# A change to a kernel

A Trainium2 kernel in Tile. Each change is traced through the code before it is run; then its result is given, and at the end why.

## The inputs

From the reference program:

~~~python
D_MODEL = 1024
BATCH = 1
SEQ = 1024
DEPTH = 1
CHUNK = 64
Q_BLOCK = 128
CONV_WIDTH = D_MODEL // 2
CONV_K = 3
DA_HEADS = 4
DA_HEAD_DIM = 64
DA_V_DIM = 2 * DA_HEAD_DIM
DA_QK_WIDTH = 2 * DA_HEADS * DA_HEAD_DIM
DA_V_WIDTH = DA_HEADS * DA_V_DIM
D_FF = 2816
ROPE_THETA = 10000.0
NORM_EPS = 1e-6
LAMBDA_STD = 0.1
IN_SPLITS = [CONV_WIDTH, CONV_WIDTH, CONV_WIDTH, DA_QK_WIDTH, DA_QK_WIDTH, DA_V_WIDTH, D_MODEL, D_MODEL]
IN_WIDTH = sum(IN_SPLITS)
kernel_name = "hybrid_conv_diffattn_macaron_block"
_drawn_inputs = setup_inputs
def setup_inputs(seed: int = 0) -> dict:
    key = jax.random.key(seed)
    ks = jax.random.split(key, 24)
    f32 = jnp.float32
    def w(k, shape, fan_in):
        return jax.random.normal(k, shape, f32) * (fan_in ** -0.5)
    def gain(k, shape):
        return 1.0 + 0.02 * jax.random.normal(k, shape, f32)
    L = DEPTH
    return {
        "x": jax.random.normal(ks[0], (BATCH, SEQ, D_MODEL), f32),
        "norm_ffn1": gain(ks[1], (L, D_MODEL)),
        "ffn1_gate": w(ks[2], (L, D_MODEL, D_FF), D_MODEL),
        "ffn1_up": w(ks[3], (L, D_MODEL, D_FF), D_MODEL),
        "ffn1_down": w(ks[4], (L, D_FF, D_MODEL), D_FF),
        "norm_mix": gain(ks[5], (L, D_MODEL)),
        "w_in": w(ks[6], (L, D_MODEL, IN_WIDTH), D_MODEL),
        "b_gate": 0.01 * jax.random.normal(ks[7], (L, 2 * D_MODEL), f32),
        "conv_w": w(ks[8], (L, CONV_K, CONV_WIDTH), CONV_K),
        "w_conv_out": w(ks[9], (L, CONV_WIDTH, D_MODEL), CONV_WIDTH),
        "lambda_q1": LAMBDA_STD * jax.random.normal(ks[10], (L, DA_HEAD_DIM), f32),
        "lambda_k1": LAMBDA_STD * jax.random.normal(ks[11], (L, DA_HEAD_DIM), f32),
        "lambda_q2": LAMBDA_STD * jax.random.normal(ks[12], (L, DA_HEAD_DIM), f32),
        "lambda_k2": LAMBDA_STD * jax.random.normal(ks[13], (L, DA_HEAD_DIM), f32),
        "subln_g": gain(ks[14], (L, DA_V_DIM)),
        "w_attn_out": w(ks[15], (L, DA_V_WIDTH, D_MODEL), DA_V_WIDTH),
        "w_o": w(ks[16], (L, D_MODEL, D_MODEL), D_MODEL),
        "norm_ffn2": gain(ks[17], (L, D_MODEL)),
        "ffn2_gate": w(ks[18], (L, D_MODEL, D_FF), D_MODEL),
        "ffn2_up": w(ks[19], (L, D_MODEL, D_FF), D_MODEL),
        "ffn2_down": w(ks[20], (L, D_FF, D_MODEL), D_FF),
        "norm_final": gain(ks[21], (D_MODEL,)),
    }
def setup_inputs(seed=0):
    import zlib
    import numpy as np
    out = dict(_drawn_inputs(seed))
    spreads = {}
    factors = {'norm_ffn1': 4.77,
     'b_gate': 26.346,
     'lambda_q1': 200.0,
     'subln_g': 41.768,
     'norm_ffn2': 21.657,
     'norm_final': 20.915,
     'lambda_q2': 43.28,
     'lambda_k2': 8.0}
    for name, (base, spread) in spreads.items():
        noise = np.random.default_rng([zlib.crc32(name.encode()), seed]).standard_normal(out[name].shape)
        drawn = base * np.exp(spread * noise) if base else spread * noise
        out[name] = __import__('jax').numpy.asarray(drawn.astype(out[name].dtype))
    for name, factor in factors.items():
        out[name] = (out[name] * factor).astype(out[name].dtype)
    return out
~~~

## The kernel

This version passes the check below. Parts that the changes do not touch are left out, as marked.

~~~python
import math
from collections import deque
from contextlib import ExitStack
import numpy as np
import concourse.bass as bass
import concourse.tile as tile
from concourse import mybir
from concourse._compat import with_exitstack
from concourse.masks import make_identity
F32 = mybir.dt.float32
F32R = mybir.dt.float32r
AF = mybir.ActivationFunctionType
ALU = mybir.AluOpType
AX = mybir.AxisListType
P = 128
SEQ = 1024
TH = 512
D = 1024
DFF = 2816
NFP = DFF // 256
NWP = 20
EPS = 1e-6
HEADS = 4
LAM_INIT = 0.8 - 0.6 * math.exp(-0.3 * 0)
NEG_BIG = -1.5e38
C_G1, C_GM, C_G2, C_GF = 0, 8, 16, 24
C_BG = 32
C_CW = 48
C_SUB = 60
C_N = 61
ORDER = (2, 1, 7, 6, 4, 5, 3)
A_STEPS = {7: (((0, 0), (0, 0), (1, 0), -1),), 6: (((0, 0), (1, 1), (0, 0), -1),), 5: (((1, 0), (1, 0), (1, 1), 1),)}
A_POST = {6: (((0, 1), (0, 1), (0, 0), -1),)}
A_USE = {1: (0, 0), 2: (0, 1), 3: (0, 1), 4: (1, 1), 5: (1, 0), 6: (0, 0), 7: (0, 0)}
B_STEPS = {7: (((0, 1), (1, 1), (0, 1), -1),), 6: (((0, 0), (0, 1), (0, 0), 1),),
           4: (((1, 0), (1, 0), (0, 0), -1),), 5: (((0, 0), (1, 1), (0, 0), -1),)}
B_USE = {1: (0, 0), 2: (1, 0), 3: (1, 1), 4: (1, 0), 5: (0, 0), 6: (0, 0), 7: (0, 1), 9: (0, 1)}
CHAIN = {2: "z", 1: "x", 7: "w", 6: "x", 4: "w", 5: "x", 3: "x"}
HEADS_OF = (2, 1, 7)
TAKES = {2: (0, 0), 1: (0, 0), 7: (1, 1), 6: (1, 0), 4: (1, 0), 5: (1, 1), 3: (0, 1)}
LAST = {(0, 0): 1, (1, 0): 4, (1, 1): 5, (0, 1): 3}
A_FIRST = {2: (0, 1), 1: (0, 0), 7: (1, 0), 6: (1, 1)}
C_FIRST = {2: (0, 0), 7: (1, 1), 6: (1, 0), 3: (0, 1)}
PLAIN = {(0, 0): 1, (1, 0): 2, (0, 1): 9, (1, 1): 3}
class Operands:
    def __init__(self, k):
        self.k = k
        self.made = {}
        self.left = {}
    def plan(self, i):
        if i in self.left or i in self.made:
            return
        self.left[i] = deque()
        def first():
            self.left[i].extend(self.tiles(i))
        self.left[i].append(None)
        def step():
            l = self.left[i]
            if not l:
                return
            if l[0] is None:
                l.popleft()
                first()
            l.popleft()()
        for _ in range(self.pieces(i)):
            self.k.bg.append(step)
    def get(self, i):
        if i not in self.left and i not in self.made:
            self.plan(i)
        l = self.left[i]
        if l and l[0] is None:
            l.popleft()
            l.extend(self.tiles(i))
        while l:
            l.popleft()()
        return self.made[i]
class Blocks(Operands):
    def __init__(self, k, nk):
        super().__init__(k)
        self.nk = nk
        self.q = [[None, None], [None, None]]
    def pieces(self, i):
        return self.nk
    def tiles(self, i):
        k = self.k
        hi, lo = self.made[i] = (k.t("Q", [P, self.nk, TH], F32R), k.t("Q", [P, self.nk, TH], F32R))
        def one(c):
            for dst, a, b, sign in B_STEPS.get(i, ()):
                d, a, b = (self.q[x][t][:, c, :] for x, t in (dst, a, b))
                k.tt(d, a, b, ALU.add if sign > 0 else ALU.subtract)
            x, t = B_USE[i]
            k.split(self.q[x][t][:, c, :], hi[:, c], lo[:, c], key="b")
        return [lambda c=c: one(c) for c in range(self.nk)]
class Stream(Operands):
    def __init__(self, k, src, chunks):
        super().__init__(k)
        self.src, self.chunks = src, chunks
        self.raw = {}
    def load(self, x):
        i, c = x
        j0, j1 = self.chunks[c]
        r = self.raw[x] = self.k.t("Q", [P, j1 - j0, TH], F32R)
        self.k.nc.sync.dma_start(r.bitcast(F32), self.src[i][:, j0:j1, :])
    def spans(self, x):
        j0, j1 = self.chunks[x[1]]
        return [slice(a, min(a + 2, j1 - j0)) for a in range(0, j1 - j0, 2)]
    def pieces(self, x):
        return len(self.spans(x))
    def tiles(self, x):
        k = self.k
        lo = self.raw.pop(x)
        hi = k.t("Q", list(lo.shape), F32R)
        self.made[x] = hi, lo
        return [lambda s=s: k.split(lo[:, s].bitcast(F32), hi[:, s], lo[:, s], key="b") for s in self.spans(x)]
class K:
    BUFS = {"Q": 19, "A": 4, "F": 4, "C": 10}
    AHEAD = 4
    BG = 4
    HP = 400
    def __init__(self, ctx, tc, io):
        self.tc = tc
        self.nc = tc.nc
        self.io = io
        self.n = 0
        ep = lambda **kw: ctx.enter_context(tc.tile_pool(**kw))
        self.sb = ep(name="sb", bufs=1)
        self.psum = ep(name="psum", bufs=1, space=bass.MemoryType.PSUM)
        self.dram = ep(name="dram", bufs=1, space=bass.MemoryType.DRAM)
        self.acc = {}
        self.queue = deque()
        self.bg = deque()
        self.rot = self.na = 0
        self.halves = deque()
        self.fixed = False
    def t(self, tag, shape, dtype=F32, bufs=None):
        self.n += 1
        return self.sb.tile(shape, dtype, tag=tag, name=f"{tag}_{self.n}", bufs=bufs or self.BUFS.get(tag, 1))
    def C(self, dtype=F32):
        return self.t("C", [P, TH], dtype)
    PS_BUFS = {"ps": 1, "sc": 2, "ot": 1, "at": 2}
    def ps(self, tag="ps"):
        self.n += 1
        w = SEQ if tag == "sc" else TH
        return self.psum.tile([P, w], F32, tag=tag, name=f"{tag}_{self.n}", bufs=self.PS_BUFS[tag])
    def psd(self):
        kind = ("sc", "at", "sc", "ps", "half", "ot", "half", "at")[self.rot % 8]
        self.rot += 1
        if kind == "half":
            return self.halves.popleft()
        r = self.ps(kind)
        if kind == "sc":
            self.halves.append(r[:, TH:])
            return r[:, :TH]
        return r
    def dt(self, name, shape):
        return self.dram.tile(shape, F32, tag=name, name=name)
    def submit(self, prep, run):
        self.queue.append((run, prep()))
        if len(self.queue) > self.AHEAD:
            self.step()
    def step(self):
        run, a = self.queue.popleft()
        run(a)
    def flush(self):
        while self.queue:
            self.step()
        self.rot, self.halves = 0, deque()
    def background(self, n=None):
        for _ in range(min(len(self.bg), n or self.BG)):
            self.bg.popleft()()
    def share(self, key, frac):
        a = self.acc.get(key, 0.0) + frac
        hit = a >= 1.0 - 1e-9
        self.acc[key] = a - 1.0 if hit else a
        return hit
    def tt(self, out, a, b, op, pool=0.0, key="tt"):
        e = self.nc.gpsimd if self.share(key, pool) else self.nc.vector
        e.tensor_tensor(out, a, b, op)
    def split(self, src, hi, lo, hi_act=1.0, lo_pool=0.0, key="s"):
        if self.share(key + "h", hi_act):
            self.nc.scalar.copy(hi, src)
        else:
            self.nc.vector.tensor_copy(hi, src)
        self.tt(lo, src, hi.bitcast(F32), ALU.subtract, lo_pool, key + "l")
    def a_sums(self, steps, get):
        for dst, a, b, sign in steps:
            self.tt(get(*dst), get(*a), get(*b), ALU.add if sign > 0 else ALU.subtract)
    def make_a(self, i, get, nk):
        self.na += 1
        o = self.t("AF"[self.na % 2], [P, 2, nk, P], F32R)
        self.split(get(*A_USE[i]), o[:, 0], o[:, 1], key="a")
        return o
    def mm3(self, ps, a, b, nk, first=True):
        hi, lo = b
        mm = lambda *x, **kw: self.nc.tensor.matmul(*x, skip_group_check=True, **kw)
        for k in range(nk):
            mm(ps, a[:, 0, k], hi[:, k], start=first and k == 0, stop=False)
            mm(ps, a[:, 0, k], lo[:, k], start=False, stop=False)
            mm(ps, a[:, 1, k], hi[:, k], start=False, stop=k == nk - 1)
    def load_raw(self, src):
        r = self.t("Q", [P, 2, 8, P])
        self.nc.sync.dma_start(r, src)
        return r
    def pair_jobs(self, raw, B, done, single=None):
        nc = self.nc
        C, bank = {}, {}
        def job(n, i):
            def prep():
                get = lambda o, k: raw[:, o, 4 * k : 4 * k + 4, :]
                self.a_sums(A_STEPS.get(i, ()), get)
                a = self.make_a(i, get, 4)
                self.a_sums(A_POST.get(i, ()), get)
                return a
            def run(a):
                b = B.get(i)
                if i in HEADS_OF:
                    bank[CHAIN[i]] = self.psd()
                ps = bank[CHAIN[i]]
                self.mm3(ps, a, b, 4, i in HEADS_OF)
                if n + 1 < len(ORDER):
                    B.plan(ORDER[n + 1])
                self.background()
                o, t = TAKES[i]
                if (o, t) not in C and LAST[o, t] == i and single is not None:
                    single(o, t, ps)
                    return
                if (o, t) not in C:
                    C[o, t] = self.C()
                    nc.scalar.copy(C[o, t], ps)
                else:
                    nc.vector.tensor_tensor(C[o, t], C[o, t], ps, ALU.add)
                if LAST[o, t] == i:
                    done(o, t, C[o, t])
            return prep, run
        return [job(n, i) for n, i in enumerate(ORDER)]
    def plain_jobs(self, raws, B, dones):
        made, acc = {}, {}
        def job(x, o, t, n, kk):
            def prep():
                if t == 0:
                    self.na += 1
                    a = made[x, o, kk] = self.t("AF"[self.na % 2], [P, 2, 4, P], F32R)
                    self.split(raws[x][:, o, 4 * kk : 4 * kk + 4, :], a[:, 0], a[:, 1], key="pa")
                return made[x, o, kk]
            def run(a):
                hi, lo = B.get(PLAIN[kk, t])
                if n == 0:
                    acc[x, o, t] = self.psd()
                ps = acc[x, o, t]
                mm = self.nc.tensor.matmul
                for q in range(4):
                    mm(ps, a[:, 0, q], hi[:, q], start=n == q == 0, stop=False)
                    mm(ps, a[:, 0, q], lo[:, q], start=False, stop=False)
                    mm(ps, a[:, 1, q], hi[:, q], start=False, stop=n == 1 and q == 3)
                self.background()
                if n == 1:
                    c = self.C()
                    self.nc.scalar.copy(c, ps)
                    dones[x](o, t, c)
            return prep, run
        return [job(x, o, t, n, kk) for t in range(2) for n, kk in enumerate((t, 1 - t)) for x in range(len(raws)) for o in range(2)]
    def two(self, a, b):
        return [x for ab in zip(a, b) for x in ab]
    def res(self, nks, W, B, key, h, scale, done, ahead=None, pre=None):
        nc = self.nc
        bank = {}
        steps = [(i, c) for i in ORDER for c in range(len(nks))]
        end = len(nks) - 1
        def job(m, i, c, j):
            nk = nks[c]
            get = lambda o, k: W(o, k, c)[:, :nk, j * P : (j + 1) * P]
            both = lambda o, k: W(o, k, c)[:, :nk, j * P : (j + 2) * P]
            def prep():
                if m == 0 and j == 0:
                    B.get(key(i, c))
                if j == 0 and m + 1 < len(steps):
                    B.plan(key(*steps[m + 1]))
                if j % 2 == 0:
                    self.a_sums(A_STEPS.get(i, ()), both)
                a = self.make_a(i, get, nk)
                if j % 2:
                    self.a_sums(A_POST.get(i, ()), lambda o, k: W(o, k, c)[:, :nk, (j - 1) * P : (j + 1) * P])
                return a
            def run(a):
                b = B.get(key(i, c))
                if m == j == 0:
                    self.fixed = True
                if c == 0 and i in HEADS_OF:
                    if CHAIN[i] == "x":
                        if j % 2 == 0:
                            bank["sc"] = self.ps("sc")
                        bank["x", j] = bank["sc"][:, j % 2 * TH : (j % 2 + 1) * TH]
                    else:
                        bank[CHAIN[i], j] = self.ps(("at", "ps", "at", "ot")[j])
                ps = bank[CHAIN[i], j]
                self.mm3(ps, a, b, nk, c == 0 and i in HEADS_OF)
                self.background(2 if i in (2, 1, 7, 6) else None)
                if c < end:
                    return
                o, t = TAKES[i]
                hs = h[o][t][:, j, :]
                nc.vector.scalar_tensor_tensor(hs, ps, scale, hs, ALU.mult, ALU.add)
                if i == 4:
                    done(0, 0, j)
                if LAST[o, t] == i != 1:
                    done(o, t, j)
                if m == len(steps) - 1 and j == 3:
                    self.fixed, self.rot, self.halves = False, 0, deque()
            return prep, run
# ... lines 310 to 318 left out
    def add_square(self, st, t, sq):
        if t not in st:
            st[t] = [sq, 1]
            return
        a = st[t][0]
        if st[t][1] == 1:
            self.nc.vector.scalar_tensor_tensor(a, a, D * EPS / P, sq, ALU.add, ALU.add)
        else:
            self.tt(a, a, sq, ALU.add)
        st[t][1] += 1
    def rstd(self, ps, n, width):
        nc = self.nc
        y = self.C()[:, :width]
        v = self.C()[:, :width]
        nc.scalar.activation(y, ps, AF.Abs_reciprocal_sqrt, scale=1.0 / n)
        nc.vector.scalar_tensor_tensor(v, ps, 0.5 / n, y, ALU.mult, ALU.mult)
        nc.vector.tensor_tensor(v, v, y, ALU.mult)
        nc.vector.scalar_tensor_tensor(v, v, -1.5, y, ALU.add, ALU.mult)
        return v
    def rstd_light(self, ps, n):
        nc = self.nc
        y, v, a = self.C(), self.C(), self.C()
        nc.scalar.activation(y, ps, AF.Abs_reciprocal_sqrt, bias=self.eps, scale=1.0 / n)
        nc.vector.tensor_scalar(v, ps, 0.5 / n, 0.5 * EPS, ALU.mult, ALU.add)
        nc.scalar.activation(a, y, AF.Square)
        nc.gpsimd.tensor_tensor(v, a, v, ALU.mult)
        nc.vector.scalar_tensor_tensor(a, v, -1.5, y, ALU.add, ALU.mult)
        return a
    def setup(self):
        nc = self.nc
        self.cst = self.t("cst", [P, C_N])
        nc.sync.dma_start(self.cst, self.io["consts"])
        self.ones = self.t("ones", [P, P])
        nc.vector.memset(self.ones, 1.0)
        self.eps = self.t("eps", [P, 1])
        nc.vector.memset(self.eps, EPS)
        self.ng = self.t("ng", [P, 32])
        nc.vector.tensor_scalar(self.ng, self.cst[:, 0:32], -1.0, None, ALU.mult)
    def ffn_loads(self, wg, wu):
        return [self.load_raw(wg[0]), self.load_raw(wu[0])]
    def ffn_in(self, raws, B, wg, wu, gd, j0=0):
        nc = self.nc
        for j in range(j0, NFP):
            rg, ru = raws
            G = {}
            def gate_done(o, t, c, G=G):
                G[o, t] = c
                nc.scalar.activation(c, c, AF.Silu)
            def gate_single(o, t, ps, G=G):
                G[o, t] = self.C()
                nc.scalar.activation(G[o, t], ps, AF.Silu)
            def up_done(o, t, c, G=G, j=j):
                self.tt(G[o, t], G[o, t], c, ALU.mult)
                self.finished(G, o, t, gd, j)
            def up_single(o, t, ps, G=G, j=j):
                nc.vector.tensor_tensor(G[o, t], G[o, t], ps, ALU.mult)
                self.finished(G, o, t, gd, j)
# ... lines 376 to 396 left out
    CH = ((0, 3), (3, 7), (7, 11))
    def ffn_out(self, hsrc, gd, wd, done, pre=None):
        nc = self.nc
        h = done.h = [[None, None], [None, None]]
        B = Stream(self, gd, self.CH)
        W = {}
        def ahead(i, c):
            B.load((i, c))
            if i in A_FIRST:
                o, kk = A_FIRST[i]
                j0, j1 = self.CH[c]
                W[o, kk, c] = self.t("Q", [P, j1 - j0, TH])
                nc.sync.dma_start(W[o, kk, c], wd[kk, o, :, j0:j1, :])
            if i in C_FIRST and c == 1:
                o, t = C_FIRST[i]
                h[o][t] = self.t("Q", [P, 4, TH])
                nc.sync.dma_start(h[o][t], hsrc[o][t])
        self.res([b - a for a, b in self.CH], lambda *x: W[x], B, lambda i, c: (i, c), h, 0.5, done, ahead, pre)
    def load_h(self, src):
        h = [[None, None], [None, None]]
        for t in range(2):
            for o in range(2):
                h[o][t] = self.t("Q", [P, 4, TH])
                self.nc.sync.dma_start(h[o][t], src[o][t])
        return h
class Finish:
    def __init__(self, k, gcol, spill):
        self.k, self.gcol, self.spill = k, gcol, spill
        self.h = None
        self.st, self.cnt = {}, {0: 0, 1: 0}
        self.B = Blocks(k, 4)
# ... lines 428 to 446 left out
    def scale(self, t):
        k = self.k
        ps = k.ps() if k.fixed else k.psd()
        with k.tc.high_priority(offset=k.HP):
            k.nc.tensor.matmul(ps, k.ones, self.st[t][0], start=True, stop=True)
            self.r = k.rstd(ps, D, TH)
    def apply(self, t, a, b):
        u = self.B.q[a][t][:, b, :]
        with self.k.tc.high_priority(offset=self.k.HP):
            self.k.tt(u, u, self.r, ALU.mult)
    def after(self, t):
        for i in (1, 2) if t == 0 else (3, 9, 7):
            self.B.plan(i)
class Start:
# ... lines 461 to 464 left out
        raws = [k.t("Q", [P, 2, 8, P]) for _ in range(2)]
        self.st, self.r, self.s, self.A, self.acc, self.G = {}, {}, {}, {}, {}, {}
        self.B = Blocks(k, 4)
        self.B.q = self.h
# ... lines 469 to 483 left out
        self.raws = raws
    WARM = 20
    def gain(self, o, j, neg=False):
        c = C_G1 + 4 * o + j
        return (self.k.ng if neg else self.k.cst)[:, c : c + 1]
    def operand(self, o, t, js):
        nc = self.k.nc
        hi, lo = self.s[o, t]
        for j in js:
            src = self.h[o][t][:, j]
            nc.scalar.activation(hi[:, j], src, AF.Copy, scale=self.gain(o, j))
            nc.vector.scalar_tensor_tensor(lo[:, j], src, self.gain(o, j), hi[:, j].bitcast(F32), ALU.mult, ALU.subtract)
    def squares(self, o, t):
        k, nc = self.k, self.k.nc
        for j in range(4):
            sq = k.C()
            nc.scalar.activation(sq, self.h[o][t][:, j], AF.Square)
            k.add_square(self.st, t, sq)
    def norm(self, t):
        k, nc = self.k, self.k.nc
        ps = self.sc[1][:, :TH] if t == 0 else k.ps("at")
        nc.tensor.matmul(ps, k.ones, self.st[t][0], start=True, stop=True)
        self.r[t] = k.rstd(ps, D, TH)
    def apply(self, t, o):
        for j in range(4):
            u = self.h[o][t][:, j]
            self.k.nc.vector.scalar_tensor_tensor(u, u, self.gain(o, j, True), self.r[t], ALU.mult, ALU.mult)
    def weights(self, x, o, kk):
        k = self.k
        k.na += 1
        a = self.A[x, o, kk] = k.t("AF"[k.na % 2], [P, 2, 4, P], F32R)
        k.split(self.raws[x][:, o, 4 * kk : 4 * kk + 4, :], a[:, 0], a[:, 1], key="pa")
    def mm(self, x, o, t, kk):
        k = self.k
        if kk == 0:
            if t == 1 and x == 0:
                self.acc[x, o] = self.sc[1 - o][:, TH:]
            else:
                self.acc[x, o] = k.ps({(0, 1, 0): "ps", (0, 1, 1): "ot", (1, 1, 1): "ps"}.get((t, x, o), "at"))
        ps, a, (hi, lo) = self.acc[x, o], self.A[x, o, kk], self.s[kk, t]
        for q in range(4):
            for n, (y, z) in enumerate(((0, hi), (0, lo), (1, hi))):
                k.nc.tensor.matmul(ps, a[:, y, q], z[:, q], start=kk == q == n == 0, stop=kk == 1 and q == 3 and n == 2)
    def ev(self, x, o, t):
        k, nc = self.k, self.k.nc
        c = k.C()
        nc.vector.scalar_tensor_tensor(c, self.acc.pop((x, o)), -1.0, self.r[t], ALU.mult, ALU.mult)
        if x == 0:
            nc.scalar.activation(c, c, AF.Silu)
            self.G[o, t] = c
        else:
            g = self.G[o, t]
            k.tt(g, g, c, ALU.mult)
            k.finished(self.G, o, t, self.gd, 0)
    def run(self, load):
        k = self.k
        XO = [(0, 0), (0, 1), (1, 0), (1, 1)]
        B = self.B.get
        self.sc = [k.ps("sc"), k.ps("sc")]
        for _ in range(self.WARM):
            k.nc.tensor.matmul(self.sc[0][:, :P], k.ones, k.ones, start=True, stop=True)
        self.operand(0, 0, (0, 1))
        self.weights(0, 0, 0)
        self.operand(0, 0, (2, 3))
        self.mm(0, 0, 0, 0)
        for x, o in XO[1:]:
            self.weights(x, o, 0)
            self.mm(x, o, 0, 0)
        self.squares(0, 0)
        self.operand(1, 0, range(4))
        for o in range(2):
            self.weights(0, o, 1)
        self.mm(0, 0, 0, 1)
        self.squares(1, 0)
        for o in range(2):
            self.weights(1, o, 1)
        self.operand(0, 1, range(4))
        self.squares(0, 1)
        self.norm(0)
        self.mm(0, 1, 0, 1)
        self.operand(1, 1, range(4))
        self.squares(1, 1)
        raws = load()
        self.mm(1, 0, 0, 1)
        self.ev(0, 0, 0)
        self.ev(0, 1, 0)
        self.mm(1, 1, 0, 1)
        self.ev(1, 0, 0)
        self.ev(1, 1, 0)
        for x, o in XO[:2]:
            self.mm(x, o, 1, 0)
        self.apply(0, 0)
        self.norm(1)
        for x, o in XO[2:]:
            self.mm(x, o, 1, 0)
        B(1)
        self.apply(0, 1)
        self.mm(*XO[0], 1, 1)
        B(2)
        for x, o in XO[1:]:
            self.mm(x, o, 1, 1)
        self.apply(1, 1)
        for x, o in XO:
            self.ev(x, o, 1)
        self.apply(1, 0)
        self.B.plan(7)
        return raws
class FinishMix(Finish):
    def __init__(self, k, gcol, spill):
        super().__init__(k, gcol, spill)
        self.ud = {x: k.dt(f"ud{x[0]}{x[1]}", [P, 4, TH]) for x in ((0, 1),)}
    def apply(self, t, a, b):
        super().apply(t, a, b)
        if (a, t) in self.ud:
            self.k.nc.sync.dma_start(self.ud[a, t][:, b, :], self.B.q[a][t][:, b, :])
class FinishOut(Finish):
    def apply(self, t, a, b):
        super().apply(t, a, b)
        self.k.nc.sync.dma_start(self.k.io["out"][a, t, :, b, :], self.B.q[a][t][:, b, :])
    def after(self, t):
        pass
class Mixer:
    def __init__(self, k):
        self.k = k
        d = k.dt
        self.qk = {(w, p): d(f"qk{w}{p}", [4, 64, SEQ]) for w in "qk" for p in range(2)}
        self.vd = [d(f"vd{h}", [P, SEQ]) for h in range(HEADS)]
        self.yd = [[d(f"yd{a}{t}", [P, 2, TH]) for t in range(2)] for a in range(2)]
        self.od = [[d(f"od{a}{t}", [P, 2, TH]) for t in range(2)] for a in range(2)]
        self.gd = [[d(f"gd{w}{j}", [P, 4, TH]) for j in range(4)] for w in range(2)]
        self.zd = [d(f"zd{j}", [P, SEQ]) for j in range(4)]
    def constants(self):
        k, nc = self.k, self.k.nc
        self.ident = k.t("ident", [P, P])
        make_identity(nc, self.ident)
        mm = k.C()
        nc.gpsimd.memset(mm[:, 0:192], 0.0)
        nc.gpsimd.memset(mm[0:1, 0:64], 1.0)
        nc.gpsimd.memset(mm[0:1, 128:192], NEG_BIG)
        self.mask = k.t("msk", [P, 192], F32R)
        nc.vector.tensor_copy(self.mask, mm[:, 0:192])
        lam = k.C()
        lv = k.C()[:, 0:256]
        nc.sync.dma_start(lv, k.io["lambdas"])
        nc.vector.tensor_tensor(lam[:, 0:64], lv[:, 0:64], lv[:, 64:128], ALU.mult)
        nc.vector.tensor_tensor(lam[:, 64:128], lv[:, 128:192], lv[:, 192:256], ALU.mult)
        ls = k.t("lams", [P, 4])
        nc.vector.tensor_reduce(ls[:, 0:2], lam[:, 0:128].rearrange("p (a b) -> p a b", b=64), AX.X, ALU.add)
        nc.scalar.activation(ls[:, 2:4], ls[:, 0:2], AF.Exp)
        self.nlam = k.t("nlam", [P, 1])
        nc.vector.tensor_tensor(self.nlam, ls[:, 3:4], ls[:, 2:3], ALU.subtract)
        nc.vector.tensor_scalar(self.nlam, self.nlam, LAM_INIT, None, ALU.subtract)
        self.gsub = k.t("gsub", [P, 1])
        nc.vector.tensor_scalar(self.gsub, k.cst[:, C_SUB : C_SUB + 1], -(1.0 - LAM_INIT), None, ALU.mult)
    def rope_done(self, which, p):
        k, nc = self.k, self.k.nc
        X = {}
        def done(o, t, c):
            X[o, t] = c
            if (1 - o, t) not in X:
                return
            x1, x2 = X[0, t], X[1, t]
            cos, sin = self.cs[:, 0, t * TH : (t + 1) * TH], self.cs[:, 1, t * TH : (t + 1) * TH]
            b, d = k.C(), k.C()
            tt = k.tt
            tt(b, x2, sin, ALU.mult)
            tt(d, x1, sin, ALU.mult)
            tt(x1, x1, cos, ALU.mult)
            tt(x2, x2, cos, ALU.mult)
            tt(x1, x1, b, ALU.subtract)
            tt(x2, x2, d, ALU.add)
            dst = self.qk[which, p]
            for hh, x in ((0, x1), (1, x2)):
                for c4 in range(4):
                    nc.sync.dma_start(dst[c4, 32 * hh : 32 * hh + 32, t * TH : (t + 1) * TH], x[32 * c4 : 32 * c4 + 32, :])
        return done
    def v_done(self, p):
        def done(o, t, c):
            self.k.nc.sync.dma_start(self.vd[2 * p + o][:, t * TH : (t + 1) * TH], c)
        return done
    def conv_done(self, j):
        k, nc = self.k, self.k.nc
        X, Z = {}, {}
        def done(o, t, c):
            X[o, t] = c
            if (1 - o, t) not in X:
                return
            z = Z[t] = k.t("C", [P, TH + 2])
            k.tt(z[:, 2:], X[1, t], X[0, t], ALU.mult)
            if len(Z) < 2:
                return
            nc.gpsimd.memset(Z[0][:, 0:2], 0.0)
            nc.vector.tensor_copy(Z[1][:, 0:2], Z[0][:, TH:])
            w = lambda a: k.cst[:, C_CW + 3 * j + a : C_CW + 3 * j + a + 1]
            for th in range(2):
                zc, z = X[0, th], Z[th]
                nc.scalar.mul(zc, z[:, 2:], w(2))
                nc.vector.scalar_tensor_tensor(zc, z[:, 1 : TH + 1], w(1), zc, ALU.mult, ALU.add)
                nc.vector.scalar_tensor_tensor(zc, z[:, 0:TH], w(0), zc, ALU.mult, ALU.add)
                nc.sync.dma_start(self.zd[j][:, th * TH : (th + 1) * TH], zc)
        return done
    def bg_done(self, jp):
        k, nc = self.k, self.k.nc
        def done(o, t, c):
            zc = k.C()
            nc.sync.dma_start(zc, self.zd[2 * jp + o][:, t * TH : (t + 1) * TH])
            k.tt(c, c, zc, ALU.mult)
            nc.sync.dma_start(self.yd[jp][t][:, o, :], c)
        return done
    def gate_bias(self, w, j, o):
        c = C_BG + 8 * w + j + 4 * o
        return self.k.cst[:, c : c + 1]
    def gate_done(self, w, j):
        k, nc = self.k, self.k.nc
        def done(o, t, c):
            if w == 0:
                nc.scalar.activation(c, c, AF.Sigmoid, bias=self.gate_bias(w, j, o))
            nc.sync.dma_start(self.gd[w][j][:, 2 * o + t, :], c)
        return done
    PAIRS = ([("g", 0, j) for j in range(4)]
             + [("k", 0), ("q", 0), ("v", 0), ("k", 1), ("q", 1), ("v", 1)]
             + [("c", 0), ("c", 1), ("b", 0), ("c", 2), ("c", 3), ("b", 1)]
             + [("g", 1, j) for j in range(4)])
    def loads(self):
        k = self.k
        r = [k.load_raw(k.io["w_in"][0]), k.load_raw(k.io["w_in"][1])]
        self.cs = k.t("Q", [P, 2, SEQ])
        k.nc.sync.dma_start(self.cs, k.io["rope"])
        return r
    def done(self, idx):
        pr = self.PAIRS[idx]
        return {"k": lambda: self.rope_done("k", pr[1]), "q": lambda: self.rope_done("q", pr[1]),
                "v": lambda: self.v_done(pr[1]), "c": lambda: self.conv_done(pr[1]),
                "b": lambda: self.bg_done(pr[1]), "g": lambda: self.gate_done(pr[1], pr[2])}[pr[0]]()
    def head(self, h):
        k, nc = self.k, self.k.nc
        p, c0 = h // 2, 2 * (h % 2)
        kst = k.t("Q", [P, 2, SEQ], F32R)
        v = k.t("Q", [P, 2, 8, P], F32R)
        self.kv[h] = (kst, v)
        for s in range(2):
            kds = []
            for a in range(2):
                kd = k.C()
                for r in range(2):
                    nc.sync.dma_start(kd[64 * r : 64 * r + 64, :], self.qk["k", p][c0 + s][:, a * TH : (a + 1) * TH])
                kds.append(kd)
            yield
            for a, kd in enumerate(kds):
                ks = kst[:, s, a * TH : (a + 1) * TH]
                nc.scalar.copy(ks, kd)
                nc.gpsimd.tensor_tensor(ks[64:128], kd[64:128], ks[64:128].bitcast(F32), ALU.subtract)
                yield
        vraws = []
        for a in range(2):
            vraws.append(k.C())
            nc.sync.dma_start(vraws[a], self.vd[h][:, a * TH : (a + 1) * TH])
        yield
        for a, vraw in enumerate(vraws):
            tp = k.ps("at")
            for b in range(4):
                nc.tensor.transpose(tp[:, b * P : (b + 1) * P], vraw[:, b * P : (b + 1) * P], self.ident)
            src = tp.rearrange("p (b n) -> p b n", n=P)
            k.split(src, v[:, 0, 4 * a : 4 * a + 4], v[:, 1, 4 * a : 4 * a + 4], 1.0, 0.0, "v")
            yield
    def load_q(self, h, qp):
        k, nc = self.k, self.k.nc
        p, c0 = h // 2, 2 * (h % 2)
        qraw = k.t("C", [P, 2, 256])
        for r in range(2):
            nc.sync.dma_start(qraw[64 * r : 64 * r + 64], self.qk["q", p][c0 : c0 + 2, :, qp * 256 : (qp + 1) * 256].rearrange("s f n -> f s n"))
        qs = self.qs[h, qp] = k.t("A", [P, 2, 2, 256], F32R)
        yield
        nc.scalar.copy(qs[:, 0], qraw)
        nc.gpsimd.tensor_tensor(qs[:, 1], qraw, qs[:, 0].bitcast(F32), ALU.subtract)
    def score(self, h, qp, qb, s):
        k, nc = self.k, self.k.nc
        qs, kst = self.qs[h, qp], self.kv[h][0]
        n = (2 * qp + qb + 1) * P
        sc = k.ps("sc")
        for a in range(0, n, TH):
            w = min(TH, n - a)
            for hl in range(2):
                nc.tensor.matmul(sc[:, a : a + w], qs[:, hl, s, qb * P : (qb + 1) * P], kst[:, s, a : a + w],
                                 start=hl == 0, stop=hl == 1 and a + w < n)
        nc.tensor.matmul(sc[:, n - 64 : n], self.mask[:, 0:128], self.mask[:, 128:192], start=False, stop=True)
        self.sc[h, qp, qb, s] = sc[:, :n]
    def peak(self, h, qp, qb, s):
        k, nc = self.k, self.k.nc
        sc = self.sc[h, qp, qb, s]
        if s == 0:
            self.e[h, qp, qb] = k.t("Q", [P, 2, SEQ]), k.t("sm", [P, 8], bufs=4)
        sm = self.e[h, qp, qb][1]
        nc.vector.tensor_reduce(sm[:, s : s + 1], sc, AX.X, ALU.max)
    def expo(self, h, qp, qb, s):
        k, nc = self.k, self.k.nc
        sc = self.sc.pop((h, qp, qb, s))
        e, sm = self.e[h, qp, qb]
        nc.scalar.mul(sm[:, 2 + s : 3 + s], sm[:, s : s + 1], -0.125)
        nc.scalar.activation(e[:, s, : sc.shape[1]], sc, AF.Exp, bias=sm[:, 2 + s : 3 + s], scale=0.125, accum_out=sm[:, 4 + s : 5 + s])
    def scaled(self, h, qp, qb):
        k, nc = self.k, self.k.nc
        e, sm = self.e[h, qp, qb]
        n = (2 * qp + qb + 1) * P
        nc.vector.reciprocal(sm[:, 6:7], sm[:, 4:5])
        nc.gpsimd.tensor_scalar(e[:, 0, :n], e[:, 0, :n], sm[:, 6:7], 1.0, ALU.mult, ALU.mult)
    def combine(self, h, qp, qb):
        k, nc = self.k, self.k.nc
        e, sm = self.e[h, qp, qb]
        n = (2 * qp + qb + 1) * P
        nc.vector.reciprocal(sm[:, 7:8], sm[:, 5:6])
        nc.vector.tensor_tensor(sm[:, 7:8], sm[:, 7:8], self.nlam, ALU.mult)
        nc.vector.scalar_tensor_tensor(e[:, 0, :n], e[:, 1, :n], sm[:, 7:8], e[:, 0, :n], ALU.mult, ALU.add)
    def turn(self, h, qp, i):
        k, nc = self.k, self.k.nc
        if i > qp:
            return
        tp = k.ps("at").rearrange("p (b q n) -> p b q n", b=2, q=2)
        for b in range(2):
            for qb in range(2):
                if not (i == qp and b == 1 and qb == 0):
                    e = self.e[h, qp, qb][0]
                    nc.tensor.transpose(tp[:, b, qb], e[:, 0, (2 * i + b) * P : (2 * i + b + 1) * P], self.ident)
        self.tp[h, qp, i] = tp
    def turned(self, h, qp, i):
        k = self.k
        if i > qp:
            return
        tp = self.tp.pop((h, qp, i))
        at = self.at[h, qp, i] = k.t("A", [P, 2, 2, 2, P], F32R)
        if i == qp:
            for b in range(2):
                k.split(tp[:, b, b:], at[:, 0, b, b:], at[:, 1, b, b:], 1.0, 0.0, "at")
            for qb in range(2):
                self.e.pop((h, qp, qb))
        else:
            k.split(tp, at[:, 0], at[:, 1], 1.0, 0.0, "at")
    def av(self, h, qp, i):
        k, nc = self.k, self.k.nc
        if i > qp:
            return
        at = self.at.pop((h, qp, i))
        v = self.kv[h][1]
        if i == 0:
            self.ot[h, qp] = k.ps("ot")[:, :256]
        ot = self.ot[h, qp]
        for b in range(2):
            f = 1 if i == qp and b == 1 else 0
            for m, (x, y) in enumerate(((0, 0), (0, 1), (1, 0))):
                nc.tensor.matmul(ot[:, f * P :], v[:, x, 2 * i + b], at[:, y, b, f:].rearrange("p q n -> p (q n)"),
                                 start=i == 0 and b == 0 and m == 0, stop=i == qp and b == 1 and m == 2)
    def result(self, h, qp):
        k, nc = self.k, self.k.nc
        osb = k.C()[:, :256]
        nc.scalar.activation(osb, self.ot.pop((h, qp)), AF.Copy)
        q0 = (qp % 2) * 256
        nc.sync.dma_start(self.od[h // 2][qp // 2][:, h % 2, q0 : q0 + 256], osb)
    def settle(self):
        if self.ready is not None:
            self.ready()
            self.ready = None
    def attend(self, fill, late):
        self.tp, self.at, self.ot = {}, {}, {}
        units = [(h, qp) for h in range(HEADS) for qp in (range(4) if h % 2 == 0 else range(3, -1, -1))]
        for i, _ in enumerate(self.head(0)):
            if i in self.FIRST:
                fill()
        for _ in self.load_q(*units[0]):
            pass
        empty = iter(())
        nxt = empty
        last = None
        for n in range(len(units) + 2):
            u = units[n] if n < len(units) else None
            p = units[n - 1] if 0 < n <= len(units) else None
            on = lambda f, x, *a: f(*x, *a) if x is not None else None
            ql = self.load_q(*units[n + 1]) if n + 1 < len(units) else empty
            if n % 4 == 1 and n // 4 + 1 < HEADS:
                nxt = self.head(n // 4 + 1)
            next(nxt, None)
            if n >= 13:
                next(late, None)
            next(ql, None)
            on(self.score, u, 0, 0)
            self.settle()
            fill()
            on(self.peak, u, 0, 0)
            on(self.expo, u, 0, 0)
# ... lines 872 to 880 left out
            on(self.scaled, u, 0)
            fill()
            next(nxt, None)
            if n >= 13:
                next(late, None)
            on(self.score, u, 1, 0)
            self.settle()
# ... lines 888 to 916 left out
    def plain(self, idxs, f):
        k, nc = self.k, self.k.nc
        H = {(0, 0): f.B.get(1), (1, 0): f.B.get(2), (1, 1): f.B.get(3)}
# ... lines 920 to 928 left out
        def weights(i, o):
            if i not in raw:
                raw[i] = k.load_raw(k.io["w_in"][i])
            r = []
            for kk in range(2):
                a = k.t("F", [P, 2, 4, P], F32R)
                k.split(raw[i][:, o, 4 * kk : 4 * kk + 4, :], a[:, 0], a[:, 1], 1.0, 0.5, "pw")
                r.append(a)
            return r
# ... lines 938 to 953 left out
                            def ready(ps=ps, o=o, t=t, w=w, j=j):
                                g = k.C()
                                nc.scalar.copy(g, ps)
                                nc.sync.dma_start(self.gd[w][j][:, 2 * o + t, :], g)
# ... lines 958 to 965 left out
    def split_y(self, src):
        k = self.k
        r = k.t("Q", [P, 2, 2, TH], F32R)
        for j in range(2):
            k.split(src[:, j], r[:, 0, j], r[:, 1, j], 0.7, 0.4, "y")
        return r
    def merge(self, w, yq, wsrc, m):
        k, nc = self.k, self.k.nc
        def weights(n, j, o):
            raw = k.t("C", [P, 4, P])
            nc.sync.dma_start(raw, wsrc[j][:, o])
            a = k.t("FA"[n % 2] if w == 1 else "F", [P, 2, 4, P], F32R)
            k.split(raw, a[:, 0], a[:, 1], 1.0, 0.5 if w == 0 else 0.0, "ma")
            return a
        def gates(j, o, t):
            g = k.C()
            nc.sync.dma_start(g, self.gd[w][j][:, 2 * o + t, :])
            if w == 1:
                nc.scalar.activation(g, g, AF.Sigmoid, bias=self.gate_bias(w, j, o))
            return g
# ... lines 986 to 988 left out
        else:
            seq = [(x, t) for t in (1, 0) for x in todo]
        ws = {x: weights(n, *x) for n, x in enumerate(todo[:2])}
        for n, ((j, o), t) in enumerate(seq):
            g = gates(j, o, t)
            a = ws[j, o]
            self.settle()
            ps = k.psd() if self.dense else k.ps()
            c = 0
            for kk in range(4):
# ... lines 999 to 1001 left out
                for x, y in ((0, 0), (0, 1), (1, 0)):
                    nc.tensor.matmul(ps, a[:, x, kk], b[:, y, kk % 2], start=c == 0, stop=c == 11)
                    c += 1
            if len(ws) < 8 and (w == 1 or n % 4 > 1):
                ws[todo[len(ws)]] = weights(len(ws), *todo[len(ws)])
            ms = m[o][t][:, j]
            if w == 0:
                def ready(ms=ms, ps=ps, g=g):
                    nc.scalar.copy(ms, ps)
                    nc.gpsimd.tensor_tensor(ms, ms, g, ALU.mult)
                self.ready = ready
                if self.dense:
                    self.settle()
            else:
                nc.vector.tensor_tensor(g, ps, g, ALU.mult)
                k.tt(ms, ms, g, ALU.add)
            yield
    NPLAIN = 4
    FIRST = (4, 5, 6, 7)
    def run(self, raws, f, load_h, done, pre):
        k, nc, io = self.k, self.k.nc, self.k.io
        B = f.B
        self.kv, self.qs, self.e, self.sc = {}, {}, {}, {}
        self.ready, self.dense = None, False
        raws = list(raws)
        ns = NWP - self.NPLAIN
        def project(jobs):
            for n, (p, r) in enumerate(jobs):
                if n == 2 and len(raws) < ns:
                    raws.append(k.load_raw(io["w_in"][len(raws)]))
                k.submit(p, r)
        project(k.plain_jobs(raws[:2], B, [self.done(0), self.done(1)]))
        for idx in range(2, ns):
            project(k.pair_jobs(raws[idx], B, self.done(idx)))
        k.flush()
        ET = mybir.EngineType
        with k.tc.manual_schedule(engines={ET.PE, ET.DVE, ET.Activation, ET.Pool}):
            m = [[k.t("Q", [P, 4, TH]) for t in range(2)] for a_ in range(2)]
            yq = [[None, None], [None, None]]
            def values():
                for t in range(2):
                    for a in range(2):
                        yq[a][t] = k.t("Q", [P, 2, 2, TH], F32R)
                        y = [k.C(), k.C()]
                        for j in range(2):
                            nc.sync.dma_start(y[j], self.yd[a][t][:, j])
                        yield
                        for j in range(2):
                            k.split(y[j], yq[a][t][:, 0, j], yq[a][t][:, 1, j], 1.0, 1.0, "y")
            oq = [[None, None], [None, None]]
            def normed():
                Y = {}
# ... lines 1054 to 1057 left out
                for t in (1, 0):
# ... lines 1059 to 1061 left out
                    for i in range(4):
                        sq = k.C()
                        nc.scalar.activation(sq, Y[t][:, i], AF.Square)
                        pss.append(k.psd())
                        nc.tensor.matmul(pss[i], k.ones, sq, start=True, stop=True)
                        yield
# ... lines 1068 to 1073 left out
            def filling():
                yield from self.plain(range(ns, NWP), f)
                for _ in late:
                    pass
                yield from self.merge(0, yq, io["w_conv_out"], m)
            late = values()
            fill = filling()
            next(fill)
            self.attend(lambda: next(fill, None), late)
# ... lines 1083 to 1085 left out
        for _ in normed():
            next(fill, None)
            next(fill, None)
        for _ in fill:
            pass
        for _ in self.merge(1, oq, io["w_attn_out"], m):
            pass
        W = {}
# ... lines 1094 to 1096 left out
        done.h = load_h()
# ... lines 1098 to 1101 left out
def block_kernel(ctx, tc, io):
# ... lines 1103 to 1108 left out
    raws = {}
    k.setup()
    ET = mybir.EngineType
# ... lines 1112 to 1127 left out
def _pairs(w, cols):
    kt = w.shape[0] // P
    a = w.reshape(kt, P, -1, P)[:, :, cols]
    a = a.reshape(kt, P, len(cols) // 2, 2, P)
    return np.ascontiguousarray(a.transpose(2, 1, 3, 0, 4))
def _quads(w):
    kt = w.shape[0] // P
    a = w.reshape(2, kt // 2, P, 2, TH)
    return np.ascontiguousarray(a.transpose(0, 3, 2, 1, 4))
def _cols(v):
    return v.reshape(-1, P).T
def _rope():
    p = (10000.0 ** (np.arange(0, 64, 2) / 64.0)).astype(np.float32)
    inv = np.float32(1.0) / p
    ang = (np.arange(SEQ, dtype=np.float32)[:, None] * inv[None, :]).astype(np.float64)
    cos, sin = np.cos(ang).astype(np.float32), np.sin(ang).astype(np.float32)
    return np.stack([np.tile(cos.T, (4, 1)), np.tile(sin.T, (4, 1))], axis=1)
def _w_in(w):
    c = {"xc": 0, "bg": 512, "cg": 1024, "q": 1536, "k": 2048, "v": 2560, "gc": 3072, "ga": 4096}
    tiles = []
# ... lines 1148 to 1160 left out
def kernel(**inputs):
# ... lines 1162 to 1166 left out
    def down(w):
        return _quads(w.reshape(NFP, 2, P, D).transpose(1, 0, 2, 3).reshape(DFF, D))
# ... lines 1169 to 1191 left out
    io = {n: nc.dram_tensor(f"in_{n}", a.shape, F32, kind="ExternalInput").ap() for n, a in arrays.items()}
    io["out"] = nc.dram_tensor("out_0", (2, 2, P, 4, TH), F32, kind="ExternalOutput").ap()
# ... lines 1194 to 1200 left out
~~~

## The check

Each version is built for the chip and then run in the instruction-level simulator with its race detector on. The run must end, and the outputs must be finite and agree with the reference within bounds. A version can fail by a data race, a semaphore race, a deadlock, NaN or inf, wrong values, a read of memory that it has not written, or a refusal by the build. The simulator fills memory that was never written with NaN and refuses most reads of bytes that still belong to an earlier tile. Tile gives a tile its slot at its first write; tiles of one tag take their slots in the order in which the code first writes them, while other ready work may be reordered; a deadlock over slots is found when the kernel is built. The race detector takes semaphore waits and drains, with what follows from them, as order. Queue order serves between TensorE's matmuls and transposes, except in the row-tile case below; on another engine it does not order a compute instruction's write after an earlier compute instruction's read, whatever the distance. It also counts as data races, when nothing orders them, two engines on one PSUM bank and 32-partition quadrant, reads included; two matmuls from different row tiles of one tiling mode into one bank and quadrant; and two Pool instructions in which different Q7 cores both read or both write the same 16 partitions, the cores being counted from each operand's start partition. A wait on an engine's compute instruction covers its earlier compute instructions. Most reads of SBUF or PSUM bytes last written under another tensor's name are refused, padding included.

## Change 1, to the kernel above

~~~diff
--- before.py
+++ after.py
@@ -129,6 +129,7 @@
         self.acc = {}
         self.queue = deque()
         self.bg = deque()
+        self.slow = deque()
         self.rot = self.na = 0
         self.halves = deque()
         self.fixed = False
@@ -165,6 +166,9 @@
         while self.queue:
             self.step()
         self.rot, self.halves = 0, deque()
+    def aside(self, n=1):
+        for _ in range(min(len(self.slow), n)):
+            self.slow.popleft()()
     def background(self, n=None):
         for _ in range(min(len(self.bg), n or self.BG)):
             self.bg.popleft()()
@@ -231,6 +235,7 @@
                     nc.vector.tensor_tensor(C[o, t], C[o, t], ps, ALU.add)
                 if LAST[o, t] == i:
                     done(o, t, C[o, t])
+                self.aside()
             return prep, run
         return [job(n, i) for n, i in enumerate(ORDER)]
     def plain_jobs(self, raws, B, dones):
@@ -611,7 +616,7 @@
         self.yd = [[d(f"yd{a}{t}", [P, 2, TH]) for t in range(2)] for a in range(2)]
         self.od = [[d(f"od{a}{t}", [P, 2, TH]) for t in range(2)] for a in range(2)]
         self.gd = [[d(f"gd{w}{j}", [P, 4, TH]) for j in range(4)] for w in range(2)]
-        self.zd = [d(f"zd{j}", [P, SEQ]) for j in range(4)]
+        self.bd = [[d(f"bd{a}{t}", [P, 2, TH]) for t in range(2)] for a in range(2)]
     def constants(self):
         k, nc = self.k, self.k.nc
         self.ident = k.t("ident", [P, P])
@@ -646,16 +651,19 @@
             cos, sin = self.cs[:, 0, t * TH : (t + 1) * TH], self.cs[:, 1, t * TH : (t + 1) * TH]
             b, d = k.C(), k.C()
             tt = k.tt
-            tt(b, x2, sin, ALU.mult)
-            tt(d, x1, sin, ALU.mult)
-            tt(x1, x1, cos, ALU.mult)
-            tt(x2, x2, cos, ALU.mult)
-            tt(x1, x1, b, ALU.subtract)
-            tt(x2, x2, d, ALU.add)
             dst = self.qk[which, p]
-            for hh, x in ((0, x1), (1, x2)):
-                for c4 in range(4):
-                    nc.sync.dma_start(dst[c4, 32 * hh : 32 * hh + 32, t * TH : (t + 1) * TH], x[32 * c4 : 32 * c4 + 32, :])
+            def products():
+                tt(b, x2, sin, ALU.mult)
+                tt(d, x1, sin, ALU.mult)
+                tt(x1, x1, cos, ALU.mult)
+            def sums():
+                tt(x2, x2, cos, ALU.mult)
+                tt(x1, x1, b, ALU.subtract)
+                tt(x2, x2, d, ALU.add)
+                for hh, x in ((0, x1), (1, x2)):
+                    for c4 in range(4):
+                        nc.sync.dma_start(dst[c4, 32 * hh : 32 * hh + 32, t * TH : (t + 1) * TH], x[32 * c4 : 32 * c4 + 32, :])
+            k.slow.extend((products, sums))
         return done
     def v_done(self, p):
         def done(o, t, c):
@@ -675,20 +683,22 @@
             nc.gpsimd.memset(Z[0][:, 0:2], 0.0)
             nc.vector.tensor_copy(Z[1][:, 0:2], Z[0][:, TH:])
             w = lambda a: k.cst[:, C_CW + 3 * j + a : C_CW + 3 * j + a + 1]
-            for th in range(2):
-                zc, z = X[0, th], Z[th]
+            def half(th):
+                zc, z, b = X[0, th], Z[th], k.C()
+                nc.sync.dma_start(b, self.bd[j // 2][th][:, j % 2])
                 nc.scalar.mul(zc, z[:, 2:], w(2))
                 nc.vector.scalar_tensor_tensor(zc, z[:, 1 : TH + 1], w(1), zc, ALU.mult, ALU.add)
                 nc.vector.scalar_tensor_tensor(zc, z[:, 0:TH], w(0), zc, ALU.mult, ALU.add)
-                nc.sync.dma_start(self.zd[j][:, th * TH : (th + 1) * TH], zc)
+                def gated():
+                    k.tt(zc, zc, b, ALU.mult)
+                    nc.sync.dma_start(self.yd[j // 2][th][:, j % 2], zc)
+                k.slow.appendleft(gated)
+            k.slow.extend((lambda: half(0), lambda: half(1)))
         return done
     def bg_done(self, jp):
         k, nc = self.k, self.k.nc
         def done(o, t, c):
-            zc = k.C()
-            nc.sync.dma_start(zc, self.zd[2 * jp + o][:, t * TH : (t + 1) * TH])
-            k.tt(c, c, zc, ALU.mult)
-            nc.sync.dma_start(self.yd[jp][t][:, o, :], c)
+            nc.sync.dma_start(self.bd[jp][t][:, o, :], c)
         return done
     def gate_bias(self, w, j, o):
         c = C_BG + 8 * w + j + 4 * o
@@ -701,15 +711,12 @@
             nc.sync.dma_start(self.gd[w][j][:, 2 * o + t, :], c)
         return done
     PAIRS = ([("g", 0, j) for j in range(4)]
-             + [("k", 0), ("q", 0), ("v", 0), ("k", 1), ("q", 1), ("v", 1)]
-             + [("c", 0), ("c", 1), ("b", 0), ("c", 2), ("c", 3), ("b", 1)]
+             + [("b", 0), ("k", 0), ("v", 0), ("q", 0), ("b", 1), ("k", 1), ("v", 1), ("q", 1)]
+             + [("c", j) for j in range(4)]
              + [("g", 1, j) for j in range(4)])
     def loads(self):
         k = self.k
-        r = [k.load_raw(k.io["w_in"][0]), k.load_raw(k.io["w_in"][1])]
-        self.cs = k.t("Q", [P, 2, SEQ])
-        k.nc.sync.dma_start(self.cs, k.io["rope"])
-        return r
+        return [k.load_raw(k.io["w_in"][0]), k.load_raw(k.io["w_in"][1])]
     def done(self, idx):
         pr = self.PAIRS[idx]
         return {"k": lambda: self.rope_done("k", pr[1]), "q": lambda: self.rope_done("q", pr[1]),
@@ -740,7 +747,7 @@
             nc.sync.dma_start(vraws[a], self.vd[h][:, a * TH : (a + 1) * TH])
         yield
         for a, vraw in enumerate(vraws):
-            tp = k.ps("at")
+            tp = k.ps("at") if h else k.psd()
             for b in range(4):
                 nc.tensor.transpose(tp[:, b * P : (b + 1) * P], vraw[:, b * P : (b + 1) * P], self.ident)
             src = tp.rearrange("p (b n) -> p b n", n=P)
@@ -845,9 +852,8 @@
     def attend(self, fill, late):
         self.tp, self.at, self.ot = {}, {}, {}
         units = [(h, qp) for h in range(HEADS) for qp in (range(4) if h % 2 == 0 else range(3, -1, -1))]
-        for i, _ in enumerate(self.head(0)):
-            if i in self.FIRST:
-                fill()
+        for _ in self.first:
+            fill()
         for _ in self.load_q(*units[0]):
             pass
         empty = iter(())
@@ -1017,7 +1023,6 @@
                 k.tt(ms, ms, g, ALU.add)
             yield
     NPLAIN = 4
-    FIRST = (4, 5, 6, 7)
     def run(self, raws, f, load_h, done, pre):
         k, nc, io = self.k, self.k.nc, self.k.io
         B = f.B
@@ -1027,15 +1032,24 @@
         ns = NWP - self.NPLAIN
         def project(jobs):
             for n, (p, r) in enumerate(jobs):
-                if n == 2 and len(raws) < ns:
+                if n in (2, 4) and len(raws) < ns:
                     raws.append(k.load_raw(io["w_in"][len(raws)]))
                 k.submit(p, r)
         project(k.plain_jobs(raws[:2], B, [self.done(0), self.done(1)]))
-        for idx in range(2, ns):
-            project(k.pair_jobs(raws[idx], B, self.done(idx)))
-        k.flush()
+        doubles = lambda idx: project(k.two(*(k.pair_jobs(raws[i], B, self.done(i)) for i in (idx, idx + 1))))
+        doubles(2)
         ET = mybir.EngineType
         with k.tc.manual_schedule(engines={ET.PE, ET.DVE, ET.Activation, ET.Pool}):
+            self.first = self.head(0)
+            for idx in range(4, ns, 2):
+                if idx == 4:
+                    self.cs = k.t("Q", [P, 2, SEQ])
+                    nc.sync.dma_start(self.cs, io["rope"])
+                if idx == ns - 4:
+                    k.slow.extend([lambda: next(self.first, None)] * 9)
+                doubles(idx)
+            k.flush()
+            k.aside(100)
             m = [[k.t("Q", [P, 4, TH]) for t in range(2)] for a_ in range(2)]
             yq = [[None, None], [None, None]]
             def values():
~~~

### Trace

1. Hunks in order.
- `K.__init__`: new deque `slow`. `K.aside(n)`: pops at most n closures from it.
- `pair_jobs.run`: `self.aside()` after each run that does not return early through `single`.
- `Mixer.__init__`: DRAM tiles `zd` leave and `bd[a][t]`, [P, 2, TH], arrive.
- `rope_done`: its arithmetic and eight stores become `products` and `sums` on `slow`.
- `conv_done`: `half(0)`, `half(1)` on `slow`; each adds a C tile `b`, a load from `bd`, and pushes `gated` to the front. `bg_done` now only stores to `bd`.
- `PAIRS` is reordered. `loads` no longer loads `cs`.
- `head`: PSUM comes from `psd()` when h is 0.
- `attend` drains `self.first`; `FIRST` goes.
- `run`: a second prefetch at n == 4, doubled pair jobs, the projections from index 4 moved into `manual_schedule`, nine `next(self.first, None)` on `slow`, and `k.aside(100)` after `k.flush()`.

2. PAIRS and weights. New order: gates 0-3, then b0 k0 v0 q0 b1 k1 v1 q1 at 4-11, c0..c3 at 12-15, gates 16-19. That is 20 = `NWP`, and `ns` = 16 as before. How `_w_in` orders the packed tiles is partly left out, so no finding rests there.

3. Raw prefetch. `project` gets 14 jobs per `doubles`; n = 2 and n = 4 each append one raw. Raws 2 and 3 must exist before `doubles(2)`. `plain_jobs` yields 16 jobs, so n = 2 and n = 4 load them, and `doubles(2)` loads 4 and 5. Every `raws[i]` exists when its jobs are built.

4. `cs`. The tile is made and loaded at idx == 4, before `doubles(4)` is submitted. The first rope closure that reads it comes from k0 in that same call. Written before read, under that name.

5. `bd` before its read. b0 is in `doubles(4)`, b1 in `doubles(8)`; both `done` calls store all four (o, t) pieces. `half` runs for c jobs from `doubles(12)` on, and reads `self.bd[j // 2][th][:, j % 2]`. Each piece was stored under the same name, and Tile tracks that dependency.

6. Order of runs. `AHEAD` is 4, so four runs lag the submissions. In a `doubles`, run r has n = r // 2, even r for the first pair and odd r for the second. `LAST` completes (0,0) at i = 1 (n = 1), (1,0) at i = 4 (n = 4), (1,1) at i = 5 (n = 5), (0,1) at i = 3 (n = 6). A rope pair therefore pushes two closures at r = 9 and two at r = 13; a conv pair pushes its two halves only at n = 6, where `len(Z)` reaches 2.

7. The `slow` queue for the ropes. k0 in `doubles(4)`: r9 pushes products, sums and pops products; r10 pops sums; r13 pushes two and pops one; the remaining sums pops at r0 of `doubles(6)`. So `qk["k", 0]` is stored long before `head(0)` reads it. q0 and k1 repeat this.

8. `head(0)`. It yields 3 times for each of two s, once after the V loads, and twice in the split loop: 9, matching `* 9`. When the nine are pushed, runs up to r9 of `doubles(10)` are done and `slow` holds one sums. r10 pops it; r11, r12, r13 pop nexts 1, 2, 3, with q1's second products and sums pushed behind. In `doubles(12)` r0-r5 pop nexts 4-9, r6 products, r7 sums. All nine are consumed.

9. C tag, 10 slots. Busiest place: `doubles(12)` r7. Live are the rope's x1, x2, b, d and, for both conv pairs, C for (0,0), (1,1), (1,0): 4 + 6 = 10. The rope's four free in that run's `aside`. It fits exactly, in program order.

10. PSUM. The two transposes of `head(0)` take two `psd` places, one after each of the w chains at r4 and r5. An x chain taken at r2 sees five later allocations before it ends at r12, less than the rotation of eight. The rotation's value on entry depends on left-out lines; no failure follows from what is printed.

11. Question: does every conv closure run? `doubles(12)`: r12 completes c0, pushes [h0, h1], pops h0, which does `k.slow.appendleft(gated)`: [g0, h1]. r13 completes c1: [g0, h1, h0', h1'], pops g0, leaving 3. In `doubles(14)` r0-r5 pop h1, g1, h0', g0', h1', g1': empty. c0 and c1 are complete.

12. The last pass. r12 of `doubles(14)` completes c2: [h0, h1], pops h0: [g0, h1]. r13 completes c3: [g0, h1, h0', h1'], pops g0: [h1, h0', h1']. `k.flush()` ends here with three entries.

13. `k.aside(100)` evaluates `for _ in range(min(len(self.slow), n))` once: min(3, 100) = 3. Pop 1 is h1, which pushes g1 to the front: [g1, h0', h1']. Pop 2 is g1. Pop 3 is h0', which pushes g0': [g0', h1']. The loop ends. The count was taken before closures that push further closures ran, so two entries remain, with a third still to be pushed by h1'.

14. What is lost: for j = 3, g0' is the only store to `self.yd[1][0][:, 1]`, and h1' with its g1' the only one to `self.yd[1][1][:, 1]`. The old `bg_done` stores to `yd` were removed.

15. Does something later run them in time? `aside` is called otherwise only in `pair_jobs.run`. `plain` and `merge` as printed do not call it, and `for _ in self.first` does not. The next pair jobs are those of a feed-forward part, after the mixer's `run`. `values()` reads earlier: `nc.sync.dma_start(y[j], self.yd[a][t][:, j])` with a = 1, j = 1, for t = 0 and t = 1, and `filling` exhausts `late` before the merge. The read therefore precedes the store in program order, and Tile can only order the late store after the read.

16. What the read meets: each `yd` is a DRAM tile of its own tag with bufs 1. The j = 0 halves of `yd[1][t]` were stored by c2; the j = 1 halves were never written and hold the simulator's NaN fill. The split then feeds the TensorE products of `merge(0, ...)`.

17. Remaining place: the unexecuted closures hold zc, b, X[0, 1] and Z[1] of c3, four C slots, through attention. That leaves six. Whether attention and `normed` fit in six depends on left-out lines, so a slot deadlock is possible but not shown.

18. Weighing. The read of the two unwritten quarters in `yd[1][0]` and `yd[1][1]` happens on every schedule, since it follows from Python's queue counts. A slot deadlock is only a possibility. The forecast is failure by a read of memory never written, with NaN as the next likeliest label.

Verdict before the run: it reads memory that it has not written, or goes out of bounds (chance of passing: 4 in 100).

### Result

The version deadlocked.

~~~text
DeadlockException: Deadlock detected!
Tile Q_783_6629 (needed by I-6630, InstDMACopy from kernel.py::206) is waiting for a slot of tag 'Q' of pool 'sb' (bufs=19); all of that tag's slots are held by Q_535_4472, Q_536_4473, Q_538_4494, Q_539_4495, Q_591_4941, Q_592_4942, Q_596_4988, Q_597_4989, Q_626_5280, Q_627_5281, Q_632_5329, Q_633_5330, Q_638_5378, Q_639_5379, Q_641_5415, Q_740_6294, Q_747_6336, Q_772_6578, Q_776_6586.
If the tiles on a line above must be live at the same time, raise bufs= for their tag or give some of them another tag.
  line 1208, in kernel: with tile.TileContext(nc, schedule_with_timeline_sim=True) as tc:
~~~

## Trying a fix

Tag Q has 19 slots. By name order the holders are fourteen operand tiles (Q_535 to Q_639), cs (Q_641), raws 12 and 13 (Q_740, Q_747), kst of head(0) (Q_772) and raw 14 (Q_776). Q_783 is raw 15, loaded at n == 4 of doubles(12). Its slot could come from cs at run 7 or raw 12 at submission 12, but next 8 first writes v at run 4, behind Q_783 in tag order. Running head(0) inside the projections with the double prefetch asks for 21. Loading raws 14 and 15 at submissions 12 and 13 of that call leaves 19 when v is written and moves no C or PSUM allocation between runs. Steps 13 to 16 hold too: `k.aside(100)` leaves conv closures unrun, so the drain must loop until `slow` is empty.

~~~diff
--- before.py
+++ after.py
@@ -1031,11 +1031,11 @@
         raws = list(raws)
         ns = NWP - self.NPLAIN
-        def project(jobs):
+        def project(jobs, at=(2, 4)):
             for n, (p, r) in enumerate(jobs):
-                if n in (2, 4) and len(raws) < ns:
+                if n in at and len(raws) < ns:
                     raws.append(k.load_raw(io["w_in"][len(raws)]))
                 k.submit(p, r)
         project(k.plain_jobs(raws[:2], B, [self.done(0), self.done(1)]))
-        doubles = lambda idx: project(k.two(*(k.pair_jobs(raws[i], B, self.done(i)) for i in (idx, idx + 1))))
+        doubles = lambda idx: project(k.two(*(k.pair_jobs(raws[i], B, self.done(i)) for i in (idx, idx + 1))), (12, 13) if idx == ns - 4 else (2, 4))
         doubles(2)
         ET = mybir.EngineType
@@ -1050,5 +1050,6 @@
                 doubles(idx)
             k.flush()
-            k.aside(100)
+            while k.slow:
+                k.aside()
             m = [[k.t("Q", [P, 4, TH]) for t in range(2)] for a_ in range(2)]
             yq = [[None, None], [None, None]]
~~~

Fourteen operands, cs, raws 12 and 13, kst and v make exactly 19. Raw 14 then takes the slot of cs, and raw 15 that of raw 12 after its last prep. Tag C peaks at 10 at run 7. The looping drain stores all of yd before values() reads it. What remains is attention, where `self.first` is exhausted and gives no fills; four fewer fills may shift slot use in left-out lines. A pass is likelier than not. Chance of passing: 73 in 100.

The patched version passed the check.

The run confirms the patched version in the simulator; it was not run on a chip. It does not test the two hunks apart, so neither the later loads nor the looping drain is proven alone. The patch removes the slot cycle by loading raws 14 and 15 after the run and the prep that free their slots. It gives up part of the prefetch: raws 14 and 15 are loaded at submissions 12 and 13, close to their first use in `doubles(14)`. The remark that fewer fills may shift slots in left-out lines was a guess.

## Why change 1 failed

The deciding rule is Tile's: tiles of one tag are first written in code order, and inside `manual_schedule` the compute engines keep program order too. When a tag is full and the next write waits for a slot, and every slot that could come free is freed only behind a still later first write of that tag, none ever comes free.

Before the change, `head(0)` ran in `attend` after `k.flush()`, and one pair at a time prefetched one raw: 14 + 1 + 2 = 17.

The drain had a second fault: `range` fixes its count before any closure runs, so closures pushed meanwhile stay behind. A read of the unwritten parts of `yd` would follow.

On a chip. The build stops while the instructions are being ordered, so no program exists and nothing reaches a chip.

The trace in hindsight. No step counted tag Q. Step 3 closed on "Every `raws[i]` exists when its jobs are built" and never asked where four raws would sit. Step 8 traced the nine `next` calls correctly, but looked only at their order, not at `kst` and `v` taking Q slots. Step 9 summed C alone, though `"Q": 19` was printed beside it.

Step 10 compared with a rotation of eight, but a "half" shares its slot with an "sc" place, so that slot can be asked for again four places later.

Step 17 named a slot deadlock, but on C, and step 18 ranked it as only possible. Its forecast of a read of memory never written was wrong for this version, because the build stopped first. Steps 11 to 16 stand by the code. The failing build stopped before that read could run; the patched version drains with `while k.slow`.

To carry over. When a change moves allocations earlier or deepens a prefetch, above all inside a manually ordered region, sum the live tiles of every shared tag at each new first write, and check that whatever frees a slot does not stand behind a write that is itself waiting for one.
